# A change to a kernel

A Trainium2 kernel in Tile for eight cores. Each change is traced through the code before it is run; then its result is given, and at the end why.

## The inputs

From the reference program:

~~~python
D_MODEL = 1024
BATCH = 1
SEQ = 256
DEPTH = 1
MEM_LEN = 256
W_A = D_MODEL
A_CONV = 3
W_B = D_MODEL
B_CONV = 31
X_HEADS = 4
X_HEAD_DIM = D_MODEL // X_HEADS
W_X = X_HEADS * X_HEAD_DIM
N_BRANCH = 3
N_IN = 3 * W_A + 2 * W_B + W_X + N_BRANCH * D_MODEL
SPLITS = [W_A, 2 * W_A, 3 * W_A, 3 * W_A + 2 * W_B, 3 * W_A + 2 * W_B + W_X]
N_GROUPS = 4
EXPERTS_PER_GROUP = 8
N_EXPERTS = N_GROUPS * EXPERTS_PER_GROUP
TOP_K_IN_GROUP = 2
D_FF_EXPERT = D_MODEL // 2
EPS = 1e-6
kernel_name = "hybrid_gated_conv_xattn_hmoe"
_drawn_inputs = setup_float32
def setup_float32(seed: int = 0) -> dict:
    key = jax.random.key(0)
    ks = jax.random.split(key, 26)
    f32 = jnp.float32
    nrm = lambda k, shape, scale: jax.random.normal(k, shape, f32) * scale
    L, D = DEPTH, D_MODEL
    return {
        "x": nrm(ks[0], (BATCH, SEQ, D), 1.0),
        "mem": nrm(ks[1], (BATCH, MEM_LEN, D), 1.0),
        "mix_norm_g": 1.0 + nrm(ks[2], (L, D), 0.02),
        "mem_norm_g": 1.0 + nrm(ks[3], (L, D), 0.02),
        "w_in": nrm(ks[4], (L, D, N_IN), D ** -0.5),
        "b_gate": nrm(ks[5], (L, N_BRANCH * D), 0.02),
        "conv_a_w": nrm(ks[6], (L, A_CONV, W_A), A_CONV ** -0.5),
        "w_out_a": nrm(ks[7], (L, W_A, D), W_A ** -0.5),
        "b_glu": nrm(ks[8], (L, 2 * W_B), 0.02),
        "conv_b_w": nrm(ks[9], (L, B_CONV, W_B), B_CONV ** -0.5),
        "conv_b_b": nrm(ks[10], (L, W_B), 0.02),
        "ln_b_g": 1.0 + nrm(ks[11], (L, W_B), 0.02),
        "ln_b_b": nrm(ks[12], (L, W_B), 0.02),
        "w_out_b": nrm(ks[13], (L, W_B, D), W_B ** -0.5),
        "b_out_b": nrm(ks[14], (L, D), 0.02),
        "w_kv": nrm(ks[15], (L, D, 2 * W_X), D ** -0.5),
        "w_out_x": nrm(ks[16], (L, W_X, D), W_X ** -0.5),
        "w_o": nrm(ks[17], (L, D, D), D ** -0.5),
        "ffn_norm_g": 1.0 + nrm(ks[18], (L, D), 0.02),
        "w_group": nrm(ks[19], (L, D, N_GROUPS), D ** -0.5),
        "b_group": nrm(ks[20], (L, N_GROUPS), 0.01),
        "w_router": nrm(ks[21], (L, D, N_EXPERTS), D ** -0.5),
        "b_router": nrm(ks[22], (L, N_EXPERTS), 0.01),
        "w_gate_up": nrm(ks[23], (L, N_EXPERTS, D, 2 * D_FF_EXPERT), D ** -0.5),
        "w_down": nrm(ks[24], (L, N_EXPERTS, D_FF_EXPERT, D), D_FF_EXPERT ** -0.5),
        "final_norm_g": 1.0 + nrm(ks[25], (D,), 0.02),
    }
def setup_float32(seed=0):
    import zlib
    import numpy as np
    out = dict(_drawn_inputs(seed))
    spreads = {}
    factors = {'mem_norm_g': 8.0,
     'b_gate': 5.542,
     'b_glu': 2.888,
     'conv_b_b': 2.955,
     'ln_b_g': 28.153,
     'ln_b_b': 24.594,
     'b_out_b': 19.254,
     'b_group': 50.04,
     'b_router': 36.1,
     'final_norm_g': 7.851,
     'ffn_norm_g': 6.869}
    for name, (base, spread) in spreads.items():
        noise = np.random.default_rng([zlib.crc32(name.encode()), seed]).standard_normal(out[name].shape)
        drawn = base * np.exp(spread * noise) if base else spread * noise
        out[name] = jnp.asarray(drawn.astype(out[name].dtype))
    for name, factor in factors.items():
        out[name] = (out[name] * factor).astype(out[name].dtype)
    return out
def setup_inputs():
    return {k: jnp.asarray(v).astype(jnp.bfloat16) for k, v in setup_float32(0).items()}
~~~

## The kernel

This version passes the check below. Lines that stand in the diff are not repeated here, as marked.

~~~python
import concourse.bass as bass
from concourse import mybir
from concourse.masks import make_identity, make_upper_triangular
BF = mybir.dt.bfloat16
F16 = mybir.dt.float16
F32 = mybir.dt.float32
ALU = mybir.AluOpType
ACTF = mybir.ActivationFunctionType
AX = mybir.AxisListType
# ... lines 10 to 16 stand in the diff
        "w_gate_up": (None, eight, None, None),
        "w_down": (None, eight, None, None),
        "conv_b_w": (None, None, eight),
        "conv_a_w": (None, None, eight),
        "conv_b_b": (None, eight),
        "ln_b_g": (None, eight),
        "ln_b_b": (None, eight),
        "b_out_b": (None, eight),
        "w_out_a": (None, None, eight),
        "w_out_b": (None, None, eight),
        "w_out_x": (None, None, eight),
        "w_o": (None, None, eight),
        "w_group": (None, eight, None),
        "w_router": (None, eight, None),
    }
def kernel(tc, ins, outs):
    nc = tc.nc
    with (
        tc.sbuf_pool(name="moe", bufs=1) as mp,
        tc.sbuf_pool(name="keep", bufs=1) as kp,
        tc.psum_pool(name="ps", bufs=1) as pp,
    ):
        E = mybir.EngineType
        with tc.manual_schedule(engines={E.PE, E.Activation, E.DVE, E.Pool, E.SP}):
            body(tc, ins, outs, mp, kp, pp)
def body(tc, ins, outs, mp, kp, pp):
    nc = tc.nc
    out = outs[0]
    G = [list(range(8))]
    V, S, P, T, D = nc.vector, nc.scalar, nc.gpsimd, nc.tensor, nc.sync
    cur = []
    nbank = [0]
    def sb(shape, dt, name, tag=None, bufs=None):
        kw = {"bufs": bufs} if bufs else {}
        return cur[-1].tile(shape, dt, name=name, tag=tag or name, **kw)
    def keep(shape, dt, name):
        return kp.tile(shape, dt, name=name)
    def bank(tag="mm", bufs=6, dt=F32):
        nbank[0] += 1
        return pp.tile([128, 512 if dt == F32 else 1024], dt, name=f"b{nbank[0]}", tag=tag, bufs=bufs)
    first = tc.sbuf_pool(name="first", bufs=1)
    cur.append(first.__enter__())
    raw = sb([128, 4, 1024], BF, "raw")
    xt, mt = raw[:, 0:2], raw[:, 2:4]
    xs = ins["x"][0].rearrange("(a p) d -> p a d", p=128)
    ms = ins["mem"][0].rearrange("(a p) d -> p a d", p=128)
    def rows128(nm):
        return ins[nm][0].rearrange("(j p) -> j p", p=128)
    vsA = sb([8, 128], BF, "vsA")
    vsB = sb([55, 128], BF, "vsB")
    vsC = sb([39, 128], BF, "vsC")
    S.dma_start(out=xt[:, 0], in_=xs[:, 0])
    D.dma_start(out=xt[:, 1], in_=xs[:, 1])
    S.dma_start(out=vsA[:], in_=rows128("mix_norm_g"))
    D.dma_start(out=vsB[24:55], in_=ins["conv_b_w"][0])
    S.dma_start(out=vsB[0:16], in_=rows128("b_glu"))
    D.dma_start(out=vsC[12:36], in_=rows128("b_gate"))
    neg = keep([128, 2], F32, "neg")
    P.memset(neg[:], -0.5)
    idb = keep([128, 128], BF, "idb")
    make_identity(nc, idb[:])
    P.dma_start(out=vsB[16:24], in_=rows128("mem_norm_g"))
    P.dma_start(out=vsC[0:8], in_=rows128("ffn_norm_g"))
    for i, nm in enumerate(("conv_b_b", "ln_b_g", "ln_b_b", "b_out_b")):
        P.dma_start(out=vsC[8 + i:9 + i], in_=ins[nm][:, :])
    P.dma_start(out=vsC[36:39], in_=ins["conv_a_w"][0])
    zw = keep([128, 512], BF, "zw")
    V.memset(zw[:], 0.0)
# ... lines 85 to 91 stand in the diff
    paced = []
    def ld(o, i):
        paced.append(D.dma_start(out=o, in_=i))
    def wload(name, src, off, n):
        t = sb([128, 8, n], BF, name)
        ld(t[:], src[:, :, bass.ds(off, n)])
        return t
    def wload0(name):
        t = sb([128, 8, 128], BF, name)
        ld(t[:], ins[name][0].rearrange("(k p) n -> p k n", p=128))
        return t
    c128 = pid * 128
    head = pid // 2
    w_gl = sb([128, 2, 8, 128], BF, "w_gl")
    ld(w_gl[:, 0], wi[:, :, bass.ds(c128 + 4096, 128)])
    ld(w_gl[:, 1], wi[:, :, bass.ds(c128 + 3072, 128)])
    w_gg, w_gv = w_gl[:, 0], w_gl[:, 1]
    ld(mt, ms)
    w_q = wload("w_q", wi, head * 256 + 5120, 256)
    w_k = wload("w_k", wkv, head * 256, 256)
    w_v = wload("w_v", wkv, head * 256 + 1024, 256)
# ... lines 113 to 122 stand in the diff
    wr = sb([128, 36], BF, "wr")
    D.dma_start(out=wr[:, 0:4], in_=ins["w_group"][0])
    D.dma_start(out=wr[:, 4:36], in_=ins["w_router"][0])
    rows = keep([1, 296], BF, "rows")
    P.memset(rows[:, 32:40], 0.0)
    D.dma_start(out=rows[:, 0:4], in_=ins["b_group"][:, :])
    D.dma_start(out=rows[:, 4:36], in_=ins["b_router"][:, :])
    D.dma_start(out=rows[:, 40:168], in_=ins["final_norm_g"][:].unsqueeze(0)[:, bass.ds(c128, 128)])
    D.dma_start(out=rows[:, 168:296], in_=ins["ffn_norm_g"][:, bass.ds(c128, 128)])
    gu, dn = [], []
# ... lines 133 to 147 stand in the diff
    id32 = keep([128, 128], F32, "id32")
    make_identity(nc, id32[:])
    idf = keep([128, 128], F16, "idf")
    make_identity(nc, idf[:])
    def rsq(t):
        P.tensor_tensor(t, t, neg[:], ALU.pow)
    def collective(dsts):
        cm = tc.collective(replica_groups=G, shared_outs=[d[:] for d in dsts], sems=len(dsts))
        return cm, cm.__enter__()
    def bcast(cc, i, src, dst, pat="R p f -> S p R f", **kw):
        cc.wait_later = getattr(cc, "wait_later", [])
        kw = kw or {"repeat": pat}
        inc = cc.remote_dma_broadcast_einops(dst[:], src, remote_sem=cc.sems[i], **kw)
# ... lines 161 to 178 stand in the diff
        return vt[:, i:i + 1]
    def tr(ps, src, a):
        for j in range(8):
            T.transpose(ps[j % 2][:, (j // 2) * 256 + a * 128:(j // 2) * 256 + a * 128 + 128], src[:, a, j * 128:(j + 1) * 128], idb[:])
    def split(ps, both, j, gc):
        sl = ps[j % 2][:, (j // 2) * 256:(j // 2) * 256 + 256]
        S.activation(both[:, 0, j], sl, ACTF.Copy, scale=col(gc + j))
        V.scalar_tensor_tensor(both[:, 1, j], sl, col(gc + j), both[:, 0, j], ALU.mult, ALU.subtract)
    def dg(eng, k):
        if eng is S:
            S.activation(dgs[:, k], idb[:], ACTF.Copy, scale=hb[:, 1 + k:2 + k])
        else:
            eng.tensor_scalar(dgs[:, k], idb[:], hb[:, 1 + k:2 + k], None, ALU.mult)
# ... lines 192 to 202 stand in the diff
    V.tensor_copy(vt[:, 10:41], vpab[:, 88:119])
    V.tensor_copy(vtr[:, 0:16], vpab[:, 64:80])
# ... lines 205 to 211 stand in the diff
    ps_g, ps_v = bank(), bank()
    rB = sb([128, 256], F32, "rB")
    rp = bank()
    def spread(src, dst):
        for a in range(2):
            T.matmul(dst[:, a * 128:(a + 1) * 128], src[:, a:a + 1].to_broadcast([128, 128]), id32[:], start=True, stop=True)
    for j in range(8):
        split(xps, xT, j, 0)
# ... lines 220 to 228 stand in the diff
    tr(mps, mt, 0)
    tr(mps, mt, 1)
    mT = sb([128, 2, 8, 256], BF, "mT")
    up = sb([128, 286], F32, "up")
    P.memset(up[:, 0:30], 0.0)
    thg = sb([128, 256], F32, "thg")
    vb = sb([128, 256], F32, "vb")
    V.tensor_tensor(thg[:], ps_g[:, 0:256], rB[:], ALU.mult)
    S.activation(thg[:], thg[:], ACTF.Tanh, bias=hb[:, 0:1], scale=0.5)
    V.tensor_tensor(vb[:], ps_v[:, 0:256], rB[:], ALU.mult)
    V.tensor_scalar(vb[:], vb[:], col(8), None, ALU.add)
    V.scalar_tensor_tensor(up[:, 30:286], thg[:], 1.0, vb[:], ALU.add, ALU.mult)
    u2 = sb([128, 2, 286], F16, "u2")
    S.copy(u2[:, 0], up[:])
    V.tensor_tensor(u2[:, 1], up[:], u2[:, 0], ALU.subtract)
    th = (pidt % 2) * 128
    thv = (pidv % 2) * 128
    ps_q = bank()
    def qproj(b):
        for j in range(8):
            for i in range(2):
                T.matmul(ps_q[:, b * 128:b * 128 + 128], w_q[:, j, b * 128:b * 128 + 128], xT[:, i, j, bass.ds(th, 128)], start=(i == 0 and j == 0), stop=(i == 1 and j == 7))
    qproj(0)
    qproj(1)
    for j in range(8):
        split(mps, mT, j, 41)
    ps_c = bank()
# ... lines 256 to 311 stand in the diff
        V.tensor_tensor(k32[:, b], kps[b][:, 0:256], rBm[:], ALU.mult)
# ... lines 313 to 341 stand in the diff
    for h1, h2 in HL:
# ... lines 343 to 359 stand in the diff
    pr = sb([128, 2, 256], F16, "pr")
# ... lines 361 to 385 stand in the diff
            c = (2 * h + m) * 128
            T.transpose(pst[:, c:c + 128], pr[:, h, m * 128:(m + 1) * 128], idf[:])
    pT = sb([128, 2, 2, 128], F16, "pT")
# ... lines 389 to 394 stand in the diff
        n = 0
        for m in range(2):
# ... lines 397 to 423 stand in the diff
        S.activation(t[:], t[:], ACTF.Tanh, bias=half[:, 2 + b:3 + b], scale=0.5)
# ... lines 425 to 438 stand in the diff
        for d in range(4):
            for b in range(2):
                T.matmul(ps_yx[:, 0:256], w_ox[:, 2 * d + b], XAv[:, d, b, h], start=(h == 0 and d == 0 and b == 0), stop=(h == 1 and d == 3 and b == 1))
# ... lines 442 to 456 stand in the diff
    P.memset(ones[:], 1.0)
    ut = keep([128, 128], F16, "ut")
    make_upper_triangular(nc, ut[:], val=1.0, diag=False)
    iot = keep([128, CAP], F32, "iot")
    P.iota(iot[:], pattern=[[1, CAP]], base=1, channel_multiplier=0, allow_small_or_imprecise_dtypes=True)
    rw_ps = bank()
    T.matmul(rw_ps[:, 0:296], onesb[:], rows[:], start=True, stop=True)
    rw = keep([128, 296], F32, "rw")
    S.copy(rw[:], rw_ps[:, 0:296])
    rbias, fg, ng = rw[:, 0:36], rw[:, 40:168], rw[:, 168:296]
    gw = keep([128, 36], F32, "gw")
    V.tensor_scalar(gw[:], wr[:], col(67), None, ALU.mult)
    ps_w = bank()
    for a in range(2):
        T.matmul(ps_w[:, a * 128:(a + 1) * 128], xo[:, a], idb[:], start=(a == 0), stop=False, skip_group_check=True)
    ps_t = bank()
    for a in range(2):
        T.matmul(ps_t[:, a * 128:(a + 1) * 128], idb[:], xo[:, a], start=(a == 0), stop=False, skip_group_check=True)
    burn(5)
    for h in range(2):
        for r in range(8):
            T.matmul(ps_w[:, 0:256], w_o[:, r], M[h][:, r], start=False, stop=(h == 1 and r == 7), skip_group_check=True)
    nT = sb([128, 256], F32, "nT", "nu")
    S.copy(nT[:], ps_w[:, 0:256])
    for a in range(2):
        for r in range(8):
            T.matmul(ps_t[:, a * 128:(a + 1) * 128], M[0][:, r, a * 128:(a + 1) * 128], w_o[:, r], start=False, stop=(a == 1 and r == 7), skip_group_check=True)
# ... lines 484 to 501 stand in the diff
    L = sb([128, 2, 37], F32, "L")
    V.tensor_reduce(L[:], Z1[:].rearrange("p r (a f) -> p a f r", a=2), AX.X, ALU.add)
    rz = sb([128, 2], F32, "rz")
    V.tensor_scalar(rz[:], L[:, :, 36], 1.0 / 1024, EPS, ALU.mult, ALU.add)
    rsq(rz[:])
    lg = sb([128, 2, 36], F32, "lg")
    for a in range(2):
        V.scalar_tensor_tensor(lg[:, a], L[:, a, 0:36], rz[:, a:a + 1], rbias, ALU.mult, ALU.add)
    Zs = sb([128, 2, 8, 128], BF, "Zs")
    for a in range(2):
        S.activation(Zs[:, a], Z[:, :, a * 128:(a + 1) * 128], ACTF.Copy, scale=rz[:, a:a + 1])
    gm = sb([128, 2], F32, "gm")
    V.tensor_reduce(gm[:], lg[:, :, 0:4], AX.X, ALU.max)
    gd = sb([128, 2, 4], F32, "gd")
    V.tensor_tensor(gd[:], lg[:, :, 0:4], gm[:].unsqueeze(2).to_broadcast([128, 2, 4]), ALU.subtract)
    pen = sb([128, 2, 4], F32, "pen")
    V.tensor_scalar(pen[:], gd[:], 0.0, -BIG, ALU.is_lt, ALU.mult)
    em = sb([128, 2, 32], F32, "em")
    V.tensor_tensor(
        em[:].rearrange("p a (g e) -> p a g e", g=4),
        lg[:, :, 4:36].rearrange("p a (g e) -> p a g e", g=4),
        pen[:].unsqueeze(3).to_broadcast([128, 2, 4, 8]), ALU.add)
    top = sb([128, 2, 8], F32, "top")
    for a in range(2):
        V.max(top[:, a], em[:, a])
    mask = sb([128, 2, 32], F16, "mask")
    V.tensor_tensor(mask[:], em[:], top[:, :, 1:2].to_broadcast([128, 2, 32]), ALU.is_ge)
    ps_p = bank()
    T.matmul(ps_p[:, 0:32], ut[:], mask[:, 0], start=True, stop=True)
    T.matmul(ps_p[:, 32:64], ut[:], mask[:, 1], start=True, stop=False)
    T.matmul(ps_p[:, 32:64], ones[:], mask[:, 0], start=False, stop=True)
    wd = sb([128, 2, 32], F32, "wd")
    V.tensor_tensor(wd[:], em[:], top[:, :, 0:1].to_broadcast([128, 2, 32]), ALU.subtract)
    pown = sb([128, 2, 4], F32, "pown")
    po = pidv * 4
    V.scalar_tensor_tensor(pown[:], ps_p[:, 0:64].rearrange("p (a e) -> p a e", a=2)[:, :, bass.ds(po, 4)], 1.0, mask[:, :, bass.ds(po, 4)], ALU.add, ALU.mult)
    sel = sb([128, 2, 4, CAP], BF, "sel")
    iotb = iot[:].unsqueeze(1).to_broadcast([128, 4, CAP])
    for a in range(2):
        V.tensor_tensor(sel[:, a], iotb, pown[:, a].unsqueeze(2).to_broadcast([128, 4, CAP]), ALU.is_equal)
    ge = sb([128, 2, 4], F32, "ge")
    S.activation(ge[:], gd[:], ACTF.Exp)
    we = sb([128, 2, 32], F32, "we")
    S.activation(we[:], wd[:], ACTF.Exp)
    zg = sb([128, 8, 4 * CAP], BF, "zg")
    for r2 in range(4):
        ps = bank()
        for r in range(2):
            for a in range(2):
                T.matmul(ps[:, r * 256:(r + 1) * 256], Zs[:, a, 2 * r2 + r], sel[:, a].rearrange("p e c -> p (e c)"), start=(a == 0), stop=(a == 1))
        (V.tensor_copy if r2 % 2 else S.copy)(zg[:, 2 * r2:2 * r2 + 2].rearrange("p r c -> p (r c)"), ps[:])
    gs = sb([128, 2], F32, "gs")
    V.tensor_reduce(gs[:], ge[:], AX.X, ALU.add)
    V.tensor_tensor(we[:], we[:], mask[:], ALU.mult)
    wsum = sb([128, 2], F32, "wsum")
    V.tensor_reduce(wsum[:], we[:], AX.X, ALU.add)
    V.tensor_tensor(wsum[:], wsum[:], gs[:], ALU.mult)
    V.reciprocal(wsum[:], wsum[:])
    V.tensor_scalar(wsum[:], wsum[:], 0.5, None, ALU.mult)
    comb = sb([128, 2, 4], F32, "comb")
    V.tensor_tensor(comb[:], we[:, :, bass.ds(po, 4)], wsum[:].unsqueeze(2).to_broadcast([128, 2, 4]), ALU.mult)
# ... lines 563 to 572 stand in the diff
        for k in range(8):
            for i in range(2):
                e = 2 * q + i
                T.matmul(ps[i * 64:(i + 1) * 64, :], zg[:, k, e * CAP:(e + 1) * CAP], gu[e][:, k, n * 512:(n + 1) * 512], start=(k == 0), stop=(k == 7))
        return ps
    def act1(q, pg):
        tg = sb([128, 512], F32, f"tg{q}")
        S.activation(tg[:], pg[:], ACTF.Tanh, scale=0.5)
        V.scalar_tensor_tensor(tg[:], tg[:], 1.0, pg[:], ALU.add, ALU.mult)
        return tg
    def act2(q, tg, pu):
        h_ = sb([128, 512], BF, f"h{q}")
        V.tensor_tensor(h_[:], tg[:], pu[:], ALU.mult)
        return h_
    def hT_(q, h_):
        ph = bank("tp", 2, BF)
        for k in range(4):
            T.transpose(ph[:, k * 128:(k + 1) * 128], h_[:, k * 128:(k + 1) * 128], idb[:])
# ... lines 591 to 605 stand in the diff
    pw = bank("tp", 2, BF)
    for a in range(2):
        for s in range(2):
            T.transpose(pw[:, s * 256 + a * 128:s * 256 + a * 128 + 128], selw[:, a].rearrange("p e c -> p (e c)")[:, s * 128:(s + 1) * 128], idb[:])
    S.copy(swT[:].rearrange("p s t -> p (s t)"), pw[:, 0:512])
# ... lines 611 to 644 stand in the diff
    V.tensor_scalar(fs[:], fs[:], 1.0 / 1024, EPS, ALU.mult, ALU.add)
    rsq(fs[:])
    ov = out[0].rearrange("(a p) d -> p a d", p=128)
    ob = [sb([128, 8, 128], BF, f"ob{a}") for a in range(2)]
    S.activation(ob[0][:], F[:, :, 0:128], ACTF.Copy, scale=fs[:, 0:1])
    V.tensor_scalar(ob[1][:], F[:, :, 128:256], fs[:, 1:2], None, ALU.mult)
    D.dma_start(out=ov[:, 1], in_=ob[1][:].rearrange("p r f -> p (r f)"))
    S.dma_start(out=ov[:, 0], in_=ob[0][:].rearrange("p r f -> p (r f)"))
    second.__exit__(None, None, None)
~~~

## The check

Each version is built for the chip and then run in the instruction-level simulator with its race detector on. The run must end, and the outputs must be finite and agree with the reference within bounds. A version can fail by a data race, a semaphore race, a deadlock, NaN or inf, wrong values, a read of memory that it has not written, or a refusal by the build. The simulator fills memory that was never written with NaN and refuses most reads of bytes that still belong to an earlier tile. Tile gives a tile its slot at its first write; tiles of one tag take their slots in the order in which the code first writes them, while other ready work may be reordered; a deadlock over slots is found when the kernel is built.

## Change 1, to the kernel above

~~~diff
--- before.py
+++ after.py
@@ -10,7 +10,7 @@
 EPS = 1e-6
 CAP = 64
 BIG = 1e30
-NT = 20
+NT = 16
 def input_shard_spec():
     eight = ("core_a", "core_b", "hbm")
     return {
@@ -85,7 +85,6 @@
     warm = keep([128, 1], F32, "warm")
     S.activation(warm[:], zw[:, 0:1], ACTF.Tanh)
     pid = D.partition_id()
-    pidt = T.partition_id()
     pidv = V.partition_id()
     wi = ins["w_in"][0].rearrange("(k p) n -> p k n", p=128)
     wkv = ins["w_kv"][0].rearrange("(k p) n -> p k n", p=128)
@@ -113,10 +112,10 @@
     w_av = wload("w_av", wi, c128, 128)
     w_gc = wload("w_gc", wi, c128 + 2048, 128)
     w_gb = wload("w_gb", wi, c128 + 1024, 128)
-    w_g = [wload(f"w_g{b}", wi, c128 + 6144 + 1024 * b, 128) for b in range(3)]
-    w_ob = wload0("w_out_b")
+    w_g = {b: wload(f"w_g{b}", wi, c128 + 6144 + 1024 * b, 128) for b in (2, 0, 1)}
     w_ox = wload0("w_out_x")
     w_oa = wload0("w_out_a")
+    w_ob = wload0("w_out_b")
     w_o = wload0("w_o")
     xo = sb([128, 2, 128], BF, "xo")
     D.dma_start(out=xo[:], in_=xs[:, :, bass.ds(c128, 128)])
@@ -133,15 +132,16 @@
     for e in range(4):
         gu.append(mp.tile([128, 8, 1024], BF, name=f"gu{e}"))
         dn.append(mp.tile([128, 4, 1024], BF, name=f"dn{e}"))
-    for q in range(2):
-        for e in (2 * q, 2 * q + 1):
-            src = ins["w_gate_up"][0, e].rearrange("(k p) n -> p k n", p=128)
-            for i in range(4):
-                ld(gu[e][:, 2 * i:2 * i + 2], src[:, 2 * i:2 * i + 2])
-        for e in (2 * q, 2 * q + 1):
-            src = ins["w_down"][0, e].rearrange("(k p) n -> p k n", p=128)
-            for i in range(2):
-                ld(dn[e][:, 2 * i:2 * i + 2], src[:, 2 * i:2 * i + 2])
+    n1 = len(paced)
+    for e in range(4):
+        src = ins["w_gate_up"][0, e].rearrange("(k p) n -> p k n", p=128)
+        for i in range(4):
+            ld(gu[e][:, 2 * i:2 * i + 2], src[:, 2 * i:2 * i + 2])
+    for e in range(4):
+        src = ins["w_down"][0, e].rearrange("(k p) n -> p k n", p=128)
+        for i in range(2):
+            ld(dn[e][:, 2 * i:2 * i + 2], src[:, 2 * i:2 * i + 2])
+    moe = paced[n1:]
     dep = mybir.DependencyInfo(mybir.DependencyClass.Sync, mybir.DependencyReason.DATA)
     for i in range(3, len(paced)):
         tc.add_manual_dep(paced[i].ins, paced[i - 3].ins.name, dep, reason="pace")
@@ -161,18 +161,19 @@
         cc.wait_inc(cc.sems[i], inc, acquire=[dst[:]])
     sta = sb([128, 8, 4], F32, "sta")
     cm1, cc1 = collective([sta])
-    def burn(n, src=None):
-        ps = bank("tp", 2, BF)[:].bitcast(F32)
+    def burn(n, tag="tp"):
+        ps = bank(tag, 2 if tag == "tp" else 6)
         for i in range(n):
             T.matmul(ps[:], zw[:, 0:128], zw[:], start=True, stop=True)
-    burn(5)
+    burn(7)
+    pidt = T.partition_id()
     ss = sb([128, 2], F32, "ss")
     junk = sb([128, 1024], BF, "junk")
     junk2 = sb([128, 1024], BF, "junk2", "mT")
     vt = keep([128, 68], F32, "vt")
     vtr = keep([128, 40], F32, "vtr")
-    vpa = bank()
-    vpab = vpa[:].bitcast(BF)
+    vpa = bank()[:].bitcast(BF)
+    vpab = bank()[:].bitcast(BF)
     hb = keep([128, 32], F32, "hb")
     dgs = sb([128, NT, 128], BF, "dgs")
     def col(i):
@@ -192,11 +193,12 @@
     V.scalar_tensor_tensor(junk2[:], xt[:, 0], 1.0, xt[:, 0], ALU.mult, ALU.mult, accum_out=ss[:, 0:1])
     S.activation(junk[:], xt[:, 1], ACTF.Square, accum_out=ss[:, 1:2])
     xps = [bank("tp", 2, BF) for _ in range(2)]
-    T.transpose(vpab[:, 0:8], vsA[:], idb[0:8, 0:8])
+    T.transpose(vpa[:, 0:8], vsA[:], idb[0:8, 0:8])
     tr(xps, xt, 0)
     tr(xps, xt, 1)
+    burn(2, "mm")
     T.transpose(vpab[:, 64:119], vsB[:], idb[0:55, 0:55])
-    V.tensor_copy(vt[:, 0:8], vpab[:, 0:8])
+    V.tensor_copy(vt[:, 0:8], vpa[:, 0:8])
     rs = sb([128, 2], F32, "rs")
     V.tensor_scalar(rs[:], ss[:], 1.0 / 1024, EPS, ALU.mult, ALU.add)
     rsq(rs[:])
@@ -205,7 +207,7 @@
     V.tensor_copy(vt[:, 8:10], vtr[:, 0:16].rearrange("p (s c) -> p s c", c=8)[:, :, bass.ds(pidv, 1)].rearrange("p s c -> p (s c)"))
     V.tensor_scalar(hb[:], vt[:, 9:41], 0.5, None, ALU.mult)
     V.tensor_copy(vt[:, 41:49], vpab[:, 80:88])
-    NP = NT // 2
+    NP = 10
     for k in range(NT - NP, NT):
         dg(P, k)
     xT = sb([128, 2, 8, 256], BF, "xT")
@@ -220,9 +222,10 @@
         for i in range(2):
             for ps, w in ((ps_g, w_gg), (ps_v, w_gv)):
                 T.matmul(ps[:, 0:256], w[:, j, :], xT[:, i, j], start=(i == 0 and j == 0), stop=(i == 1 and j == 7))
-        if j == 5:
+        if j == 2:
             spread(rs, rp)
-    S.copy(rB[:], rp[:, 0:256])
+        if j == 3:
+            S.copy(rB[:], rp[:, 0:256])
     for k in range(NT - NP):
         dg(S if k % 2 else V, k)
     mps = [bank("tp", 2, BF) for _ in range(2)]
@@ -256,56 +259,47 @@
     for i in range(2):
         for k in range(NT):
             T.matmul(ps_c[:, 0:256], dgs[:, k], u2[:, i, k:k + 256], start=(i == 0 and k == 0), stop=(i == 1 and k == NT - 1))
-    vpb = bank()
-    vpbb = vpb[:].bitcast(BF)
+    vpbb = bank()[:].bitcast(BF)
     T.transpose(vpbb[:, 0:39], vsC[:], idb[0:39, 0:39])
-    cv = [sb([128, 256], F32, f"cv{i}") for i in range(2)]
-    for i in range(2):
-        V.tensor_scalar(cv[i][:], up[:, NT + i:NT + i + 256], hb[:, 1 + NT + i:2 + NT + i], None, ALU.mult)
-    for k in range(NT + 2, 31):
-        c_ = cv[(k - NT) % 2]
-        V.scalar_tensor_tensor(c_[:], up[:, k:k + 256], hb[:, 1 + k:2 + k], c_[:], ALU.mult, ALU.add)
-    V.tensor_copy(vt[:, 49:61], vpbb[:, 0:12])
-    V.tensor_tensor(cv[1][:], cv[0][:], cv[1][:], ALU.add)
-    V.scalar_tensor_tensor(cv[0][:], ps_c[:, 0:256], col(57), cv[1][:], ALU.add, ALU.add)
-    ssm = sb([128, 2], F32, "ssm")
-    for a in range(2):
-        S.activation(junk[:], mt[:, a], ACTF.Square, accum_out=ssm[:, a:a + 1])
-    P.tensor_scalar(ssm[:], ssm[:], 1.0 / 1024, EPS, ALU.mult, ALU.add)
-    rsq(ssm[:])
-    def proj(w, rhs, c0=0, ps=None, js=range(8)):
-        ps = ps or bank()
+    def proj(w, rhs, c0=0):
+        ps = bank()
         n = 8 * len(rhs)
-        for j in js:
+        for j in range(8):
             for i, r in enumerate(rhs):
                 k = j * len(rhs) + i
                 T.matmul(ps[:, 0:256], w[:, j, c0:c0 + 128], r[:, j], start=(k == 0), stop=(k == n - 1))
         return ps
     mTs = [mT[:, 0], mT[:, 1]]
     xTs = [xT[:, 0], xT[:, 1]]
-    k0 = proj(w_k, mTs, 0, js=range(4))
-    ps_ct = bank()
-    for a in range(2):
-        T.matmul(ps_ct[:, a * 128:(a + 1) * 128], cv[0][:, a * 128:(a + 1) * 128], id32[:], start=True, stop=True)
-    ct = ps_ct[:, 0:256].rearrange("p (a c) -> p a c", a=2)
-    st = sb([128, 4], F32, "st")
-    V.tensor_reduce(st[:, 0:2], ct, AX.X, ALU.add)
-    for a in range(2):
-        S.activation(junk[:, 0:128], ct[:, a], ACTF.Square, accum_out=st[:, 2 + a:3 + a])
-    bcast(cc1, 0, st[:], sta)
-    cm1.__exit__(None, None, None)
-    proj(w_k, mTs, 0, k0, range(4, 8))
-    rpm = bank()
-    spread(ssm, rpm)
-    kps = [k0, proj(w_k, mTs, 128)]
-    rBm = sb([128, 256], F32, "rBm")
-    S.copy(rBm[:], rpm[:, 0:256])
+    ssm = sb([128, 2], F32, "ssm")
+    for a in range(2):
+        S.activation(junk[:], mt[:, a], ACTF.Square, accum_out=ssm[:, a:a + 1])
+    P.tensor_scalar(ssm[:], ssm[:], 1.0 / 1024, EPS, ALU.mult, ALU.add)
+    rsq(ssm[:])
     q32 = sb([128, 2, 128], F32, "q32")
     qq = sb([128, 2, 2, 128], F16, "qq")
     for b in range(2):
         V.tensor_tensor(q32[:, b], ps_q[:, b * 128:b * 128 + 128], rB[:, bass.ds(thv, 128)], ALU.mult)
     S.copy(qq[:, 0], q32[:])
     V.tensor_tensor(qq[:, 1], q32[:], qq[:, 0], ALU.subtract)
+    cv = [sb([128, 256], F32, f"cv{i}") for i in range(2)]
+    tap_ = [NT]
+    def taps(n):
+        for k in range(tap_[0], min(31, tap_[0] + n)):
+            c_ = cv[(k - NT) % 2]
+            if k < NT + 2:
+                V.tensor_scalar(c_[:], up[:, k:k + 256], hb[:, 1 + k:2 + k], None, ALU.mult)
+            else:
+                V.scalar_tensor_tensor(c_[:], up[:, k:k + 256], hb[:, 1 + k:2 + k], c_[:], ALU.mult, ALU.add)
+            tap_[0] = k + 1
+    taps(7)
+    V.tensor_copy(vt[:, 49:61], vpbb[:, 0:12])
+    kps = [proj(w_k, mTs, 0)]
+    rpm = bank()
+    spread(ssm, rpm)
+    kps.append(proj(w_k, mTs, 128))
+    rBm = sb([128, 256], F32, "rBm")
+    S.copy(rBm[:], rpm[:, 0:256])
     k32 = sb([128, 2, 256], F32, "k32")
     kk = sb([128, 2, 2, 256], F16, "kk")
     for b in range(2):
@@ -313,29 +307,13 @@
         S.copy(kk[:, 0, b], k32[:, b])
     for b in range(2):
         V.tensor_tensor(kk[:, 1, b], k32[:, b], kk[:, 0, b], ALU.subtract)
-    SG = [sb([128, 8, 256], F16, "SGh", "w_gl"), sb([128, 8, 256], F16, "SGl", "w_q")]
-    XA = sb([128, 8, 2, 256], F16, "XA", "raw")
-    XAf = XA[:].rearrange("p r h f -> p r (h f)")
-    A = sb([128, 8, 256], F16, "A", "w_k")
-    cm2, cc2 = collective([SG[0], SG[1], XAf, A])
-    V.tensor_copy(vt[:, 64:67], vpbb[:, 36:39])
-    V.tensor_copy(vtr[:, 0:24], vpbb[:, 12:36])
-    V.tensor_copy(vt[:, 61:64], vtr[:, 0:24].rearrange("p (s c) -> p s c", c=8)[:, :, bass.ds(pidv, 1)].rearrange("p s c -> p (s c)"))
-    V.tensor_copy(vt[:, 67:68], vt[:, 49:57][:, bass.ds(pidv, 1)])
-    half = keep([128, 5], F32, "half")
-    V.tensor_scalar(half[:, 0:2], vt[:, 58:60], 0.5, None, ALU.mult)
-    V.tensor_scalar(half[:, 2:5], vt[:, 61:64], 0.5, None, ALU.mult)
-    sr = sb([128, 4], F32, "sr")
-    V.tensor_reduce(sr[:], sta[:].rearrange("p r f -> p f r"), AX.X, ALU.add)
-    V.tensor_scalar(sr[:], sr[:], 1.0 / 1024, None, ALU.mult)
-    lv = sb([128, 2], F32, "lv")
-    V.tensor_tensor(lv[:], sr[:, 0:2], sr[:, 0:2], ALU.mult)
-    V.tensor_tensor(lv[:], sr[:, 2:4], lv[:], ALU.subtract)
-    V.tensor_scalar(lv[:], lv[:], 0.0, EPS, ALU.max, ALU.add)
-    rsq(lv[:])
-    nu = sb([128, 2, 128], F32, "nu")
-    for a in range(2):
-        V.tensor_scalar(nu[:, a], ct[:, a], sr[:, a:a + 1], lv[:, a:a + 1], ALU.subtract, ALU.mult)
+    def vproj(a):
+        ps = bank()
+        for i in range(2):
+            for j in range(8):
+                T.matmul(ps[:, 0:256], mT[:, i, j, a * 128:(a + 1) * 128], w_v[:, j, :], start=(i == 0 and j == 0), stop=(i == 1 and j == 7))
+        return ps
+    vps = [vproj(0)]
     ps_s = bank()
     HL = ((0, 0), (0, 1), (1, 0))
     n = 0
@@ -343,17 +321,8 @@
         for b in range(2):
             T.matmul(ps_s[:, 0:256], qq[:, h1, b], kk[:, h2, b], start=(n == 0), stop=(n == 5))
             n += 1
-    def vproj(a):
-        ps = bank()
-        for i in range(2):
-            for j in range(8):
-                T.matmul(ps[:, 0:256], mT[:, i, j, a * 128:(a + 1) * 128], w_v[:, j, :], start=(i == 0 and j == 0), stop=(i == 1 and j == 7))
-        return ps
-    vps = [vproj(0)]
-    ps_n = bank()
-    for a in range(2):
-        T.matmul(ps_n[:, a * 128:(a + 1) * 128], nu[:, a], id32[:], start=True, stop=True)
     vps.append(vproj(1))
+    taps(3)
     mx = sb([128, 1], F32, "mx")
     sm = sb([128, 1], F32, "sm")
     pe = sb([128, 256], F32, "pe")
@@ -361,25 +330,30 @@
     V.tensor_reduce(mx[:], ps_s[:, 0:256], AX.X, ALU.max)
     V.tensor_scalar(mx[:], mx[:], -0.0625, None, ALU.mult)
     S.activation(pe[:], ps_s[:, 0:256], ACTF.Exp, bias=mx[:], scale=0.0625, accum_out=sm[:])
-    lth = sb([128, 256], F32, "lth", "thg")
-    S.activation(lth[:], ps_n[:, 0:256], ACTF.Tanh, bias=half[:, 1:2], scale=half[:, 0:1])
-    ls = sb([128, 256], F32, "ls", "vb")
+    taps(2)
     V.reciprocal(sm[:], sm[:])
     V.tensor_scalar(pe[:], pe[:], sm[:], None, ALU.mult)
     S.copy(pr[:, 0], pe[:])
+    taps(1)
     V.tensor_tensor(pr[:, 1], pe[:], pr[:, 0], ALU.subtract)
-    V.tensor_scalar(ls[:], ps_n[:, 0:256], half[:, 0:1], half[:, 1:2], ALU.mult, ALU.add)
-    V.scalar_tensor_tensor(ls[:], lth[:], 1.0, ls[:], ALU.add, ALU.mult)
-    sp = sb([128, 2, 256], F16, "sp")
-    S.copy(sp[:, 0], ls[:])
-    V.tensor_tensor(sp[:, 1], ls[:], sp[:, 0], ALU.subtract)
-    bcast(cc2, 0, sp[:, 0], SG[0])
-    bcast(cc2, 1, sp[:, 1], SG[1])
+    taps(9)
+    V.tensor_tensor(cv[1][:], cv[0][:], cv[1][:], ALU.add)
+    V.scalar_tensor_tensor(cv[0][:], ps_c[:, 0:256], col(57), cv[1][:], ALU.add, ALU.add)
     vv = sb([128, 2, 2, 256], F16, "vv")
     for a in range(2):
         S.activation(vv[:, a, 0], vps[a][:, 0:256], ACTF.Copy, scale=ssm[:, a:a + 1])
         V.scalar_tensor_tensor(vv[:, a, 1], vps[a][:, 0:256], ssm[:, a:a + 1], vv[:, a, 0], ALU.mult, ALU.subtract)
     ps_av = proj(w_av, xTs)
+    ps_ct = bank()
+    for a in range(2):
+        T.matmul(ps_ct[:, a * 128:(a + 1) * 128], cv[0][:, a * 128:(a + 1) * 128], id32[:], start=True, stop=True)
+    ct = ps_ct[:, 0:256].rearrange("p (a c) -> p a c", a=2)
+    st = sb([128, 4], F32, "st")
+    g_st = V.tensor_reduce(st[:, 0:2], ct, AX.X, ALU.add)
+    for a in range(2):
+        S.activation(junk[:, 0:128], ct[:, a], ACTF.Square, accum_out=st[:, 2 + a:3 + a])
+    bcast(cc1, 0, st[:], sta)
+    cm1.__exit__(None, None, None)
     pst = bank("tp", 2, F16)
     for h in range(2):
         for m in range(2):
@@ -389,6 +363,15 @@
     S.copy(pT[:].rearrange("p h m t -> p (h m t)"), pst[:, 0:512])
     rB2 = sb([128, 256], F32, "rB2")
     V.tensor_tensor(rB2[:], rB[:], rB[:], ALU.mult)
+    av = sb([128, 256], F32, "av", "k32")
+    V.tensor_tensor(av[:], ps_av[:, 0:256], rB2[:], ALU.mult)
+    V.tensor_copy(vt[:, 64:67], vpbb[:, 36:39])
+    V.tensor_copy(vtr[:, 0:24], vpbb[:, 12:36])
+    V.tensor_copy(vt[:, 61:64], vtr[:, 0:24].rearrange("p (s c) -> p s c", c=8)[:, :, bass.ds(pidv, 1)].rearrange("p s c -> p (s c)"))
+    V.tensor_copy(vt[:, 67:68], vt[:, 49:57][:, bass.ds(pidv, 1)])
+    half = keep([128, 5], F32, "half")
+    V.tensor_scalar(half[:, 0:2], vt[:, 58:60], 0.5, None, ALU.mult)
+    V.tensor_scalar(half[:, 2:5], vt[:, 61:64], 0.5, None, ALU.mult)
     ps_gc = proj(w_gc, xTs)
     ps_x = bank()
     for b in range(2):
@@ -397,27 +380,56 @@
             for h1, h2 in HL:
                 T.matmul(ps_x[:, b * 128:(b + 1) * 128], vv[:, m, h1, b * 128:(b + 1) * 128], pT[:, h2, m], start=(n == 0), stop=(n == 5))
                 n += 1
-    av = sb([128, 256], F32, "av", "k32")
-    V.tensor_tensor(av[:], ps_av[:, 0:256], rB2[:], ALU.mult)
-    xb = sb([128, 2, 256], F16, "xb")
-    S.copy(xb[:, 0], ps_x[:, 0:256])
-    V.tensor_tensor(xb[:, 1], ps_x[:, 0:256], xb[:, 0], ALU.subtract)
-    bcast(cc2, 2, xb[:].rearrange("p h f -> p (h f)"), XAf)
+    SG = [sb([128, 8, 256], F16, "SGh", "w_gl"), sb([128, 8, 256], F16, "SGl", "w_q")]
+    XA = sb([128, 8, 2, 256], F16, "XA", "raw")
+    XAf = XA[:].rearrange("p r h f -> p r (h f)")
+    A = sb([128, 8, 256], F16, "A", "w_k")
+    M = [sb([128, 8, 256], F16, "Mh", "mT"), sb([128, 8, 256], F16, "Ml", "w_v")]
+    Z1 = keep([128, 8, 74], F32, "Z1")
+    Z = keep([128, 8, 256], BF, "Z")
+    cm2, cc2 = collective([XAf, A, SG[0], SG[1], M[0], M[1], Z1, Z])
     ga = sb([128, 258], F32, "ga")
     P.memset(ga[:, 0:2], 0.0)
     V.tensor_tensor(ga[:, 2:258], ps_gc[:, 0:256], av[:], ALU.mult)
-    ps_gb = proj(w_gb, xTs)
+    xb = sb([128, 2, 256], F16, "xb")
+    S.copy(xb[:, 0], ps_x[:, 0:256])
+    g_xb = V.tensor_tensor(xb[:, 1], ps_x[:, 0:256], xb[:, 0], ALU.subtract)
+    bcast(cc2, 0, xb[:].rearrange("p h f -> p (h f)"), XAf)
+    sr = sb([128, 4], F32, "sr")
+    V.tensor_reduce(sr[:], sta[:].rearrange("p r f -> p f r"), AX.X, ALU.add)
+    V.tensor_scalar(sr[:], sr[:], 1.0 / 1024, None, ALU.mult)
+    lv = sb([128, 2], F32, "lv")
+    V.tensor_tensor(lv[:], sr[:, 0:2], sr[:, 0:2], ALU.mult)
+    V.tensor_tensor(lv[:], sr[:, 2:4], lv[:], ALU.subtract)
+    V.tensor_scalar(lv[:], lv[:], 0.0, EPS, ALU.max, ALU.add)
+    rsq(lv[:])
     ca_ = sb([128, 256], F32, "ca_", "cv1")
     V.tensor_scalar(ca_[:], ga[:, 0:256], col(64), None, ALU.mult)
     for k in (1, 2):
         V.scalar_tensor_tensor(ca_[:], ga[:, k:k + 256], col(64 + k), ca_[:], ALU.mult, ALU.add)
+    nu = sb([128, 2, 128], F32, "nu")
+    for a in range(2):
+        V.tensor_scalar(nu[:, a], ct[:, a], sr[:, a:a + 1], lv[:, a:a + 1], ALU.subtract, ALU.mult)
     V.scalar_tensor_tensor(ca_[:], ca_[:], 1.0 / 64, rB[:], ALU.mult, ALU.mult)
+    ps_gb = proj(w_gb, xTs)
     ab = sb([128, 256], F16, "ab")
     V.tensor_tensor(ab[:], ps_gb[:, 0:256], ca_[:], ALU.mult)
-    bcast(cc2, 3, ab[:], A)
-    cm2.__exit__(None, None, None)
+    bcast(cc2, 1, ab[:], A)
+    ps_n = bank()
+    for a in range(2):
+        T.matmul(ps_n[:, a * 128:(a + 1) * 128], nu[:, a], id32[:], start=True, stop=True)
+    lth = sb([128, 256], F32, "lth", "thg")
+    S.activation(lth[:], ps_n[:, 0:256], ACTF.Tanh, bias=half[:, 1:2], scale=half[:, 0:1])
+    ls = sb([128, 256], F32, "ls", "vb")
+    V.tensor_scalar(ls[:], ps_n[:, 0:256], half[:, 0:1], half[:, 1:2], ALU.mult, ALU.add)
+    V.scalar_tensor_tensor(ls[:], lth[:], 1.0, ls[:], ALU.add, ALU.mult)
+    sp = sb([128, 2, 256], F16, "sp")
+    S.copy(sp[:, 0], ls[:])
+    g_sp = V.tensor_tensor(sp[:, 1], ls[:], sp[:, 0], ALU.subtract)
+    bcast(cc2, 2, sp[:, 0], SG[0])
+    bcast(cc2, 3, sp[:, 1], SG[1])
     sg = []
-    for b in (1, 2, 0):
+    for b in (2, 0, 1):
         ps = proj(w_g[b], xTs)
         t = sb([128, 256], F32, f"sg{b}")
         V.tensor_tensor(t[:], ps[:, 0:256], rB[:], ALU.mult)
@@ -425,14 +437,7 @@
         c = 32.0 if b == 0 else 0.5
         S.activation(t[:], t[:], ACTF.Copy, scale=c, bias=c)
         sg.append(t)
-    sg = [sg[2], sg[0], sg[1]]
-    M = [sb([128, 8, 256], F16, "Mh", "mT"), sb([128, 8, 256], F16, "Ml", "w_v")]
-    Z1 = keep([128, 8, 74], F32, "Z1")
-    Z = keep([128, 8, 256], BF, "Z")
-    cm3, cc3 = collective([M[0], M[1], Z1, Z])
-    ps_yb = proj(w_ob, SG)
-    mb = sb([128, 256], F32, "mb", "cv1")
-    V.scalar_tensor_tensor(mb[:], ps_yb[:, 0:256], col(60), sg[1][:], ALU.add, ALU.mult)
+    sg = [sg[1], sg[2], sg[0]]
     ps_yx = bank()
     XAv = XA[:].rearrange("p (d th) h (b t) -> p d b h th t", th=2, b=2)
     for h in range(2):
@@ -442,15 +447,17 @@
     ps_ya = proj(w_oa, [A])
     mx_ = sb([128, 256], F32, "mx_", "k32")
     V.tensor_tensor(mx_[:], ps_yx[:, 0:256], sg[2][:], ALU.mult)
-    V.tensor_tensor(mb[:], mb[:], mx_[:], ALU.add)
     ma = sb([128, 256], F32, "ma", "q32")
     V.tensor_tensor(ma[:], ps_ya[:, 0:256], sg[0][:], ALU.mult)
-    V.tensor_tensor(ma[:], ma[:], mb[:], ALU.add)
+    V.tensor_tensor(mx_[:], ma[:], mx_[:], ALU.add)
+    ps_yb = proj(w_ob, SG)
+    V.scalar_tensor_tensor(ma[:], ps_yb[:, 0:256], col(60), sg[1][:], ALU.add, ALU.mult)
+    V.tensor_tensor(ma[:], ma[:], mx_[:], ALU.add)
     mg = sb([128, 2, 256], F16, "mg", "rBm")
     S.copy(mg[:, 0], ma[:])
-    V.tensor_tensor(mg[:, 1], ma[:], mg[:, 0], ALU.subtract)
-    bcast(cc3, 0, mg[:, 0], M[0])
-    bcast(cc3, 1, mg[:, 1], M[1])
+    g_mg = V.tensor_tensor(mg[:, 1], ma[:], mg[:, 0], ALU.subtract)
+    bcast(cc2, 4, mg[:, 0], M[0])
+    bcast(cc2, 5, mg[:, 1], M[1])
     onesb = keep([1, 128], BF, "onesb")
     P.memset(onesb[:], 1.0)
     ones = keep([128, 128], F16, "ones")
@@ -484,18 +491,21 @@
     ps_l = bank()
     for a in range(2):
         T.matmul(ps_l[:, a * 64:a * 64 + 36], nT[:, a * 128:(a + 1) * 128], gw[:], start=True, stop=True)
+    burn(6)
     jk = sb([128, 128], F32, "jk", "vb")
     pay = keep([128, 2, 37], F32, "pay")
     for a in range(2):
         S.activation(jk[:], ps_t[:, a * 128:(a + 1) * 128], ACTF.Square, accum_out=pay[:, a, 36:37])
     V.tensor_copy(pay[:, :, 0:36], ps_l[:, 0:128].rearrange("p (a f) -> p a f", a=2)[:, :, 0:36])
-    bcast(cc3, 2, pay[:].rearrange("p a f -> p (a f)"), Z1)
+    bcast(cc2, 6, pay[:].rearrange("p a f -> p (a f)"), Z1)
     xnew = keep([128, 2, 128], F32, "xnew")
     V.tensor_copy(xnew[:].rearrange("p a f -> p (a f)"), ps_t[:, 0:256])
     zx = keep([128, 2, 128], BF, "zx")
-    V.tensor_tensor(zx[:], xnew[:], ng.unsqueeze(1).to_broadcast([128, 2, 128]), ALU.mult)
-    bcast(cc3, 3, zx[:].rearrange("p a f -> p (a f)"), Z)
-    cm3.__exit__(None, None, None)
+    g_zx = V.tensor_tensor(zx[:], xnew[:], ng.unsqueeze(1).to_broadcast([128, 2, 128]), ALU.mult)
+    bcast(cc2, 7, zx[:].rearrange("p a f -> p (a f)"), Z)
+    cm2.__exit__(None, None, None)
+    for i, g in ((0, g_st), (2, g_sp), (5, g_mg), (7, g_zx)):
+        tc.add_manual_dep(moe[i].ins, g.ins.name, dep, reason="exchange first")
     first.__exit__(None, None, None)
     second = tc.sbuf_pool(name="second", bufs=1, reuse_waits="tile")
     cur.append(second.__enter__())
@@ -563,10 +573,10 @@
     selw = sb([128, 2, 4, CAP], BF, "selw")
     for a in range(2):
         V.tensor_tensor(selw[:, a], sel[:, a], comb[:, a].unsqueeze(2).to_broadcast([128, 4, CAP]), ALU.mult)
-    Y = sb([128, 8, 256], BF, "Y")
+    Y = [sb([128, 8, 128], BF, f"Y{a}") for a in range(2)]
     F = sb([128, 8, 130 * 2], BF, "F")
     F32v = F[:].bitcast(F32)
-    cm4, cc4 = collective([Y, F32v])
+    cm4, cc4 = collective([Y[0], Y[1], F32v])
     swT = sb([128, 2, 256], BF, "swT")
     def gate_up(q, n):
         ps = bank()
@@ -591,15 +601,6 @@
         hT = sb([128, 4, 128], BF, f"hT{q}")
         S.copy(hT[:].rearrange("p k s -> p (k s)"), ph[:, 0:512])
         return hT
-    def down(q, hT):
-        yb = sb([128, 1024], BF, f"yb{q}")
-        for n in range(2):
-            ps = bank()
-            for k in range(4):
-                for i in range(2):
-                    T.matmul(ps[i * 64:(i + 1) * 64, :], hT[:, k, i * 64:(i + 1) * 64], dn[2 * q + i][:, k, n * 512:(n + 1) * 512], start=(k == 0), stop=(k == 3))
-            (S.copy if n else V.tensor_copy)(yb[:, n * 512:(n + 1) * 512], ps[:])
-        return yb
     pg0 = gate_up(0, 0)
     tg0 = act1(0, pg0)
     pu0 = gate_up(0, 1)
@@ -611,34 +612,48 @@
     h0 = act2(0, tg0, pu0)
     pg1 = gate_up(1, 0)
     tg1 = act1(1, pg1)
+    hT0 = hT_(0, h0)
     pu1 = gate_up(1, 1)
-    hT0 = hT_(0, h0)
     h1 = act2(1, tg1, pu1)
-    y0 = down(0, hT0)
+    yb = [sb([128, 1024], BF, f"yb{q}") for q in range(2)]
+    pcs = {(a, n): bank() for n in range(2) for a in range(2)}
+    def down(q, n, hT):
+        ps = bank("tp", 2)
+        for k in range(4):
+            for i in range(2):
+                T.matmul(ps[i * 64:(i + 1) * 64, :], hT[:, k, i * 64:(i + 1) * 64], dn[2 * q + i][:, k, n * 512:(n + 1) * 512], start=(k == 0), stop=(k == 3))
+        (S.copy if n else V.tensor_copy)(yb[q][:, n * 512:(n + 1) * 512], ps[:])
+    def combine(q, n, a):
+        T.matmul(pcs[a, n][:], swT[:, q, a * 128:(a + 1) * 128], yb[q][:, n * 512:(n + 1) * 512], start=(q == 0), stop=(q == 1))
+    down(0, 0, hT0)
     hT1 = hT_(1, h1)
-    y1 = down(1, hT1)
-    ysb = [y0, y1]
-    Pt = sb([128, 8, 2, 128], BF, "Pt")
-    pcs = {}
-    for a in range(2):
-        for n in range(2):
-            pcs[a, n] = bank()
-            for q in range(2):
-                T.matmul(pcs[a, n][:], swT[:, q, a * 128:(a + 1) * 128], ysb[q][:, n * 512:(n + 1) * 512], start=(q == 0), stop=(q == 1))
-            (S.copy if n else V.tensor_copy)(Pt[:, 4 * n:4 * n + 4, a], pcs[a, n][:].rearrange("p (r f) -> p r f", r=4))
-    bcast(cc4, 0, Pt[:].rearrange("p s a f -> p s (a f)"), Y, rearrange="R p S f -> S p R f")
+    down(0, 1, hT0)
+    down(1, 0, hT1)
+    for n in range(2):
+        for a in range(2):
+            combine(0, n, a)
+    down(1, 1, hT1)
+    Pt = sb([128, 2, 8, 128], BF, "Pt")
+    for n in range(2):
+        for a in range(2):
+            combine(1, n, a)
+            (S.copy if a else V.tensor_copy)(Pt[:, a, 4 * n:4 * n + 4].rearrange("p r f -> p (r f)"), pcs[a, n][:])
+    burn(5)
+    for a in range(2):
+        bcast(cc4, a, Pt[:, a], Y[a], rearrange="R p S f -> S p R f")
     fin = keep([128, 130 * 2], BF, "fin")
     fin32 = fin[:].bitcast(F32)
     xf = sb([128, 2, 128], F32, "xf")
     fj = sb([128, 128], F32, "fj")
     psf = bank()
-    for r in range(8):
-        T.matmul(psf[:, 0:256], idb[:], Y[:, r], start=(r == 0), stop=(r == 7))
+    for a in range(2):
+        for r in range(8):
+            T.matmul(psf[:, a * 128:(a + 1) * 128], idb[:], Y[a][:, r], start=(r == 0), stop=(r == 7))
     V.tensor_tensor(xf[:].rearrange("p a f -> p (a f)"), psf[:, 0:256], xnew[:].rearrange("p a f -> p (a f)"), ALU.add)
     V.tensor_tensor(fin[:, 0:256].rearrange("p (a f) -> p a f", a=2), xf[:], fg.unsqueeze(1).to_broadcast([128, 2, 128]), ALU.mult)
     for a in range(2):
         S.activation(fj[:], xf[:, a], ACTF.Square, accum_out=fin32[:, 128 + a:129 + a])
-    bcast(cc4, 1, fin32, F32v)
+    bcast(cc4, 2, fin32, F32v)
     cm4.__exit__(None, None, None)
     fs = sb([128, 2], F32, "fs")
     V.tensor_reduce(fs[:], F32v[:, :, 128:130].rearrange("p r a -> p a r"), AX.X, ALU.add)
~~~

### Trace

1. The hunks, in order.
   - NT goes 20 to 16. `pidt` moves after `burn`. The loads become `w_g` (a dict), with `w_ob` later.
   - Expert loads: all `gu`, then all `dn`, kept as `moe`.
   - `burn` takes a tag. `vpa` and `vpab` become two banks.
   - NP is fixed at 10. `spread`/`rB` move to j == 2 and 3.
   - Taps go into `taps(n)`. `vproj`, `cv`, `ct`, `st`, `nu` and `ls` move.
   - `cm2` and `cm3` merge into one collective of eight outputs. Order of `sg` and of the mixing sums changes.
   - Four manual deps tie `moe` loads to DVE instructions.
   - `Y` is split in two with three semaphores in `cm4`. `down` is split by half, and `combine` accumulates over q.

2. Are all 31 taps used once? `ps_c` runs k = 0..15 over `dgs`, whose diagonals come from `dg(P, k)` for 6..15 and S/V for 0..5. `taps(7)` does 16..22, `taps(3)` 23..25, `taps(2)` 26..27, `taps(1)` 28, and `taps(9)` stops at 31 with 29 and 30. Taps 16 and 17 start `cv[0]` and `cv[1]`. The last read is `up[:, 30:286]`, inside 286 columns, with `hb[:, 31:32]` inside 32. Complete.

3. Early PSUM, tag "mm", six slots. First writes: vpa, burn, vpab, ps_g, ps_v, rp. Then `ps_q` needs a freed slot: vpa's only read is `V.tensor_copy(vt[:, 0:8], vpa[:, 0:8])`, earlier. `ps_c` takes the burn bank, which has no reader. `vpbb` can take vpab's, last read by the printed copy to `vt[:, 41:49]`. Each predecessor ends earlier in code.

4. Does the middle run out of banks? At `ps_s` the earlier tiles are ps_c, vpbb, k0, rpm, k1 and vps0: six. `ps_s` needs one back. k0, k1 and rpm are freed by `k32` and `rBm`, which stand before it and need only earlier PE work. With vps1 the live set is ps_c, vpbb, vps0, ps_s, vps1, and ps_av is the sixth. `ps_ct` comes after `cv[0]` has read `ps_c`, and `vps` is read by `vv` before too. `ps_gc` comes after the `vpbb` copies, `ps_x` and `ps_gb` after `av`; `ct` lives only to `nu`, before `ps_n`. No slot waits on a later reader.

5. Reads of moved names. `col(57)` reads `vt`, written by the 49:61 copy after `taps(7)`. `half` and columns 64:67 are written before `ca_` and `lth`. `rB` is copied at j == 3 from `rp`, complete at j == 2, and its first use is `thg`. `rs` is computed before the split loop. `th` uses `pidt` after its new line. Nothing is read before its writer.

6. Tags shared in SBUF. `Mh` takes "mT" and `Ml` takes "w_v" now at `cm2`, earlier than before. Could a peer write over live `mT`? Its last readers are the k projections and `vproj(0)`, `vproj(1)`, all earlier than `collective([XAf, A, SG[0], ...])`. "w_gl", "w_q", "raw" and "w_k" likewise have their last printed readers earlier (`ssm` squares for `raw`). `av` on "k32" follows `kk`; `ca_` on "cv1" follows the sum into `cv[0]`; `ma` on "q32" and `mg` on "rBm" follow theirs. The shared outputs' slots are free of later readers.

7. Waits inside one long collective. `XA`, `A` and `SG` were read after `cm2.__exit__`; now they are read while it is open. Does `bcast` order the read? It calls `cc.wait_inc(cc.sems[i], inc, acquire=[dst[:]])` at once, and the passing code read `M` in `w_o` matmuls before `cm3` closed, and `Y` before `cm4` closed, by the same helper. Indices 0..7 match the list XAf, A, SGh, SGl, Mh, Ml, Z1, Z, each semaphore used once. `sta` is still read after `cm1` exits. One increment source set per wait remains.

8. Do the manual deps form a cycle? `tc.add_manual_dep(moe[i].ins, g.ins.name, ...)` has the same direction as the pacing: `moe[i]` waits for g. The SP queue holds at `moe[0]` for `g_st`, at `moe[2]` for `g_sp`, `moe[5]` for `g_mg`, `moe[7]` for `g_zx`. Which SP work lies behind? Of printed SP work only the output DMA. `w_o`, `xo`, `wr` and `rows`, needed by `g_zx`, are queued before. `gu` is read first in `gate_up`, after `g_zx`. If the broadcasts were issued by SP, `moe[2]` would wait on `g_sp`, which needs `sta` sent behind it. The printed lines do not name the issuing engine, so this stays a risk rather than a finding. The forward reference itself is a plain DVE-to-SP wait.

9. Gates. Loads append in the order b = 2, 0, 1, and `sg = [sg[1], sg[2], sg[0]]` gives b = 0, 1, 2. `mx_` becomes `ma + mx_`, then `ma = (yb + col(60)) * sg[1]` and adds `mx_`: the same three terms. Values hold.

10. MoE tail. `pcs` reserves nothing until written; order (0,0),(1,0),(0,1),(1,1) in (a, n) is both creation and first-write order. Four "mm" banks are held, `psf` is a fifth; the gate_up banks are freed by `act1` and `act2`, earlier. On "tp", each `down` or `ph` bank is copied out before the second next one is needed. Accumulation with start at q = 0 and stop at q = 1 is interleaved across four banks, one group per bank. The Trainium skill says `first_mm` clears the bits of its own bank in the quadrants written, so none disturbs another.

11. `psf` puts two groups in one bank, a = 0 whole and then a = 1. The second start clears bits only, not data, as the skill's PSUM page states; a = 0 is finished, so its sums stay. `Pt[:, a]` is [128, 8, 128], and the four blocks 4n..4n+3 match 512 columns. `Y[a]` is [128, 8, 128], and `F32v` uses index 2 of three.

12. Space and legality. `dgs` shrinks by 4 × 256 = 1024 bytes per partition; `Y`, `Pt` and `yb` keep their totals. `burn` writes 512 fp32, one bank. Pool gains only `dg` work in SBUF. No PSUM operand reaches Pool.

13. Weighing. The riskiest new access is the early claim of `mT` and `w_v` by `M`, closed by both `vproj` calls standing before `collective`. The riskiest ordering is the forward deps on the SP queue, closed for printed work by all needed loads preceding `moe`. No certain fault was found; the forecast is a pass, with a hang the main remainder.

Verdict before the run: it passes the check (chance of passing: 75 in 100).

### Result

The version passed the check.

## Why change 1 passed

A near version deadlocked:

~~~text
concourse.bass_interp.DeadlockException: Deadlock detected!
Tile b6_267 (needed by I-268, InstMatmult from kernel.py::167) is waiting for a slot of tag 'tp' of pool 'ps' (bufs=2); all of that tag's slots are held by b4_248, b5_249.
If the tiles on a line above must be live at the same time, raise bufs= for their tag or give some of them another tag.
Core 0, ins I-189, InstDMACopy from kernel.py::93 deadlocked waiting for instruction I-623, InstTensorReduce from kernel.py::352 to complete in instruction I-189
Core 0, ins I-190, InstDMACopy from kernel.py::93 deadlocked waiting for instruction I-189, InstDMACopy from kernel.py::93 to start in instruction I-190
[cut]
~~~

From that version to this one:

~~~diff
--- before.py
+++ after.py
@@ -162,6 +162,6 @@
     sta = sb([128, 8, 4], F32, "sta")
     cm1, cc1 = collective([sta])
-    def burn(n, src=None):
-        ps = bank("tp", 2, BF)[:].bitcast(F32)
+    def burn(n, tag="tp"):
+        ps = bank(tag, 2 if tag == "tp" else 6)
         for i in range(n):
             T.matmul(ps[:], zw[:, 0:128], zw[:], start=True, stop=True)
@@ -197,5 +197,5 @@
     tr(xps, xt, 0)
     tr(xps, xt, 1)
-    burn(2)
+    burn(2, "mm")
     T.transpose(vpab[:, 64:119], vsB[:], idb[0:55, 0:55])
     V.tensor_copy(vt[:, 0:8], vpa[:, 0:8])
~~~

The riskiest spot is the new dummy-matmul call between `tr(xps, xt, 1)` and the `vpab` transpose. It holds because the call is `burn(2, "mm")`. The two `xps` banks fill tag "tp" (bufs=2) until the loop `split(xps, xT, j, 0)` has read them. In "mm" the burn takes the second of six slots, after `vpa` and before `vpab`.

The near version called `burn(2)`, so its bank had tag "tp". The message gives exactly that: `b6_267`, needed by I-268, an InstMatmult, waits for a slot of 'tp' held by `b4_248` and `b5_249`. By bank count, b1 is the first burn, b2 and b3 are `vpa` and `vpab`, and b4 and b5 are `xps`. The rest of the cycle is likely this: on PE the `vpab` transpose stands behind the burn; on DVE `V.tensor_copy(vt[:, 10:41], vpab[:, 88:119])` waits for that transpose and stands ahead of `split`, whose reads would free the banks.

The lines on I-189, I-190 and I-623 are consequences: likely the first expert load held by `g_st`.

The slot count comes from the code and the message. In the original kernel the first `burn(5)` came before `xps` was written.

On a chip. No chip run of this version is shown, and a pass in the simulator leaves that open.

The trace in hindsight. The forecast was right. Step 3 decided it: it lists "vpa, burn, vpab" as the first "mm" tiles, which places the burn where slots were free. It did not say why "tp" would have failed there, with both banks held by `xps`.

Step 12 is false: "Pool gains only `dg` work". Before, `NP = NT // 2` was 10 (taps 10 to 19); now it is 10 (taps 6 to 15), so Pool gains none.

The other counts hold on recount: 31 taps, 1024 bytes off `dgs`, the bank lists of steps 3, 4 and 10. Step 8 left open which engine issues the broadcasts; the pass settles that the four forward deps do not hang in the simulator. The lines that steps 5 and 6 rest on are all printed, in the kernel or in the diff.

To carry over. When a filler matmul is inserted between the writes of a tag's tiles and their reads, count that tag's held slots at that point, and check whether the reads that free them queue behind later work on the same engine.
